# A change to a kernel

A Trainium2 kernel in Tile. Each change is traced through the code before it is run; then its result is given, and at the end why.

## The inputs

From the reference program:

~~~python
D_MODEL = 1024
BATCH = 1
SEQ = 1024
DEPTH = 1
N_MIXERS = 2
FNET_GROUPS = 8
FNET_GROUP_DIM = D_MODEL // FNET_GROUPS
DIFF_HEADS = 8
DK = D_MODEL // (2 * DIFF_HEADS)
DV = 2 * DK
QK_WIDTH = DIFF_HEADS * 2 * DK
V_WIDTH = DIFF_HEADS * DV
Q_BLOCK = 128
ALIBI_MAX_BIAS = 8.0
D_FF = 2816
CONV_WIDTH = 3
LN_EPS = 1e-5
ALPHA = (2.0 * DEPTH) ** 0.25
BETA = (8.0 * DEPTH) ** -0.25
kernel_name = "hybrid_fnet_diffattn_encoder"
_drawn_inputs = setup_inputs
def setup_inputs(seed: int = 0) -> dict:
    key = jax.random.key(seed)
    keys = iter(jax.random.split(key, 64))
    def nrm(shape, scale):
        return jax.random.normal(next(keys), shape, jnp.float32) * scale
    def gain(n):
        return 1.0 + nrm((n,), 0.02)
    d = {}
    d["x"] = nrm((BATCH, SEQ, D_MODEL), 1.0)
    d["c"] = nrm((BATCH, D_MODEL), 1.0)
    def ada(prefix):
        d[prefix + "ada_w"] = nrm((D_MODEL, 6 * D_MODEL), 0.5 * D_MODEL ** -0.5)
        d[prefix + "ada_b"] = nrm((6 * D_MODEL,), 0.01)
    def ln(name):
        d[name + "_g"] = gain(D_MODEL)
        d[name + "_b"] = nrm((D_MODEL,), 0.01)
    def ffn(prefix):
        d[prefix + "ffn_w_up"] = nrm((D_MODEL, 2 * D_FF), BETA * D_MODEL ** -0.5)
        d[prefix + "ffn_conv_w"] = nrm((CONV_WIDTH, 2 * D_FF), CONV_WIDTH ** -0.5)
        d[prefix + "ffn_conv_b"] = nrm((2 * D_FF,), 0.01)
        d[prefix + "ffn_w_down"] = nrm((D_FF, D_MODEL), BETA * D_FF ** -0.5)
    ada("l0_")
    d["l0_fnet_w_out"] = nrm((D_MODEL, D_MODEL), BETA * D_MODEL ** -0.5)
    ln("l0_ln_mix")
    ffn("l0_")
    ln("l0_ln_ffn")
    ada("l1_")
    w_qk = nrm((D_MODEL, 2 * QK_WIDTH), D_MODEL ** -0.5)
    w_v = nrm((D_MODEL, V_WIDTH), BETA * D_MODEL ** -0.5)
    d["l1_attn_w_in"] = jnp.concatenate([w_qk, w_v], axis=1)
    d["l1_attn_lambda_q1"] = nrm((DK,), 0.1)
    d["l1_attn_lambda_k1"] = nrm((DK,), 0.1)
    d["l1_attn_lambda_q2"] = nrm((DK,), 0.1)
    d["l1_attn_lambda_k2"] = nrm((DK,), 0.1)
    d["l1_attn_subln_g"] = gain(DV)
    d["l1_attn_w_out"] = nrm((V_WIDTH, D_MODEL), BETA * V_WIDTH ** -0.5)
    ln("l1_ln_mix")
    ffn("l1_")
    ln("l1_ln_ffn")
    return d
def setup_inputs(seed=0):
    import zlib
    import numpy as np
    out = dict(_drawn_inputs(seed))
    spreads = {}
    factors = {'l0_ada_b': 8.0,
     'l0_ln_mix_g': 7.338,
     'l0_ln_mix_b': 14.852,
     'l0_ffn_conv_b': 64.0,
     'l0_ln_ffn_g': 8.004,
     'l0_ln_ffn_b': 16.336,
     'l0_ffn_w_up': 3.813,
     'l0_ffn_conv_w': 3.782,
     'l0_ffn_w_down': 3.751}
    for name, (base, spread) in spreads.items():
        noise = np.random.default_rng([zlib.crc32(name.encode()), seed]).standard_normal(out[name].shape)
        drawn = base * np.exp(spread * noise) if base else spread * noise
        out[name] = __import__('jax').numpy.asarray(drawn.astype(out[name].dtype))
    for name, factor in factors.items():
        out[name] = (out[name] * factor).astype(out[name].dtype)
    return out
~~~

## The kernel

This version passes the check below. Parts that the changes do not touch are left out, as marked.

~~~python
import math
from contextlib import ExitStack, nullcontext
import concourse.bass as bass
import concourse.tile as tile
from concourse import mybir
from concourse._compat import with_exitstack
F32 = mybir.dt.float32
F32R = mybir.dt.float32r
AF = mybir.ActivationFunctionType
ALU = mybir.AluOpType
MS = bass.MemoryType
S = 1024
D = 1024
F = 2816
NB = F // 128
KT = D // 128
ALPHA = 2.0 ** 0.25
EPS = 1e-5
HALF_DC = 0.5 * S / math.sqrt(S * 128.0)
ON_POOL = frozenset((
    "ve2",
))
IN_NAMES = (
    "x", "xm", "c", "ada_w", "ada_b", "ada_b2", "ada_bc", "w_ab", "w_ny", "mix_g", "mix_b", "w_up", "cw",
    "w_down", "ffn_g", "ffn_b", "dft_seq", "dft_ch", "alt", "ny_mask", "ident",
)
@with_exitstack
def encoder_layer(ctx: ExitStack, tc: tile.TileContext, I, out: bass.AP):
    nc = tc.nc
    act, dve, pool, pe, sp = nc.scalar, nc.vector, nc.gpsimd, nc.tensor, nc.sync
    cp = ctx.enter_context(tc.tile_pool(name="cp", bufs=1))
    sm = ctx.enter_context(tc.tile_pool(name="sm", bufs=6))
    big = ctx.enter_context(tc.tile_pool(name="big", bufs=1))
    dram = ctx.enter_context(tc.tile_pool(name="dram", bufs=1, space=MS.DRAM))
    def slot(i, shape, dt, name):
        return big.tile([128] + list(shape), dt, tag=f"s{i}", name=name)
    x1d = dram.tile([S, D], F32, name="x1d")
    gd = dram.tile([NB, 128, S], F32, name="gd")
    def split(hi, lo, src, eng=None):
        act.activation(hi, src, AF.Copy)
        (eng or dve).tensor_tensor(lo, src, hi, ALU.subtract)
    def E(name):
        return pool if name in ON_POOL else dve
    mhalf = cp.tile([128, 1], F32, name="mhalf")
    pool.memset(mhalf, -0.5)
    ccol = cp.tile([128, KT], F32, name="ccol")
    sp.dma_start(ccol, I["c"])
    pairs = ((0, 4), (2, 6), (1, 5), (3, 7))
    xt = [None] * 8
    stage_c1 = []
    def c1_load(n):
        while len(stage_c1) < n:
            i = len(stage_c1)
            r = slot(36 + i, [2, 512], F32, f"c1raw{i}")
            sp.dma_start(r, I["dft_seq"][i])
            stage_c1.append(r)
    for pr in pairs:
        for t in pr[::-1]:
            xt[t] = slot(t, [D], F32, f"x{t}")
            sp.dma_start(xt[t], I["x"][128 * t : 128 * t + 128, :])
    c1_load(3)
    sel = cp.tile([128, 4, 128], F32, tag="sel", name="sel")
    pool.memset(sel, 0.0)
    for i in range(4):
        pool.memset(sel[32 * i : 32 * i + 1, i, :], 1.0)
    ca = cp.tile([128, KT], F32, name="ca")
    act.activation(ca, ccol, AF.Silu)
    cb = cp.tile([128, KT, 32], F32, name="cb")
    dve.tensor_copy(cb, ca.unsqueeze(2).broadcast_to([128, KT, 32]))
    ps = ctx.enter_context(tc.tile_pool(name="ps", bufs=1, space=MS.PSUM))
    def bank(i, name, shape=(512,)):
        return ps.tile([128] + list(shape), F32, tag=f"b{i}", name=name)
    n_x = [5]
    def xbank(name):
        n_x[0] += 1
        return bank(n_x[0] % 8, name)
    mod_r = {}
    n_aw = [0]
    AW = {1: (31, 32, 33, 34, 35, 47), 2: (31, 32, 33, 44), 0: (31, 32, 33, 44), 3: (31, 32, 33, 44),
          4: (31, 32, 33, 4, 5), 5: (31, 32, 28, 29)}
    def ada_load(sec, part=0, parts=1):
        n = 1024 // parts
        abt = cp.tile([128, 256], F32, tag="abt", bufs=2, name=f"abt{sec}_{part}")
        sp.dma_start(abt[:, : n // 4], I["ada_b"][sec] if parts == 1 else I["ada_b2"][sec, part])
        ws = []
        c0 = 1024 * sec + n * part
        for i in range(KT // parts):
            sl = AW[sec]
            w = slot(sl[(i if sec in (4, 5) else n_aw[0]) % len(sl)], [parts, n], F32, f"aw{sec}_{part}_{i}")
            n_aw[0] += 1
            rows = I["ada_w"][128 * parts * i : 128 * parts * (i + 1), c0 : c0 + n]
            sp.dma_start(w, rows.rearrange("(k p) n -> p k n", p=128))
            ws += [w[:, k, :] for k in range(parts)]
        return abt, ws, n // 4, f"{sec}_{part}"
    pms = {}
    adab = cp.tile([128, 6, 8], F32, name="adab")
    sp.dma_start(adab, I["ada_bc"].rearrange("s p k -> p s k"))
    def ada_mm(sec, loaded, col=None, bk=7, plus=0.0, c0=0, kts=range(KT)):
        abt, ws, q, nm = loaded
        if kts[0] == 0:
            pms[sec] = bank(bk, f"ada{nm}", (q,))
        pm = pms[sec]
        for kt in kts:
            for g in range(4):
                pe.matmul(pm[32 * g : 32 * g + 32, :], cb[:, kt, :], ws[kt][:, q * g : q * g + q],
                          start=(kt == 0), stop=(kt == KT - 1), tile_position=(0, 32 * g))
        if kts[-1] != KT - 1:
            return
        if col is not None:
            act.activation(abt[:, :q], pm, AF.Copy)
        else:
            dve.tensor_tensor(abt[:, :q], pm, abt[:, :q], ALU.add)
        mod_r[sec] = abt
        if col is not None:
            nb_ = q // 128
            pt = bank(7, f"adat{nm}", (nb_, 128))
            for b in range(nb_):
                pe.transpose(pt[:, b, :], abt[:, 128 * b : 128 * b + 128], ident)
            dst, src = col.rearrange("p (i b) -> p i b", b=nb_), pt.rearrange("p b (i r) -> p i b r", r=32)[:, :, :, 0]
            bias = adab[:, sec, c0 : c0 + 4 * nb_].rearrange("p (i b) -> p i b", b=nb_)
            dve.scalar_tensor_tensor(dst, src, plus, bias, ALU.add, ALU.add)
    def row_bcast(sec, dst, get_bank, scale=1.0):
        for h in range(2):
            pb = get_bank(f"bc{sec}_{h}")
            for q in range(2):
                pe.matmul(pb[:, 256 * q : 256 * q + 256], sel[:, 2 * h + q, :], mod_r[sec], start=True, stop=True)
            act.activation(dst[:, 512 * h : 512 * h + 512], pb, AF.Copy, scale=scale)
    SH1, SC1, G1, SH2, SC2, G2 = range(6)
    ident = cp.tile([128, 128], F32, name="ident")
    sp.dma_start(ident, I["ident"])
    sc1 = cp.tile([128, 8], F32, name="sc1")
    for part in range(2):
        ada_mm(SC1, ada_load(SC1, part, 2), sc1[:, 4 * part : 4 * part + 4], plus=1.0, c0=4 * part)
    sh1 = cp.tile([128, 8], F32, name="sh1")
    dch = slot(45, [512], F32, "dch")
    sp.dma_start(dch, I["dft_ch"])
    altc = cp.tile([128, 1], F32, name="altc")
    sp.dma_start(altc, I["alt"])
    nym = cp.tile([128, 8], F32, name="nym")
    sp.dma_start(nym, I["ny_mask"])
    plain = (0, 2)
    bw = {t: slot(9 + 2 * t, [512], F32, f"bw{t}") for t in plain}
    bh, bl = [], []
    for t in range(4):
        if t in plain:
            hl = slot(8 + 2 * t, [2, 512], F32R, f"bhl{t}")
            pr = ({512: hl[:, 0]}, {512: hl[:, 1]})
        else:
            pr = [slot(8 + 2 * t + i, [D], F32R, f"b{i}{t}") for i in range(2)]
            pr = [{c: v[:, c : c + 512] for c in (0, 512)} for v in pr]
        bh.append(pr[0])
        bl.append(pr[1])
    eh = [[slot(16 + 4 * t + 2 * q, [D], F32R, f"eh{q}{t}") for t in range(2)] for q in range(2)]
    el = [[slot(17 + 4 * t + 2 * q, [D], F32R, f"el{q}{t}") for t in range(2)] for q in range(2)]
    n_f = [2]
    def fold_split(name, a, b, op, h, l, cs):
        if h is None:
            E(f"f{name}_{cs.start}").tensor_tensor(l, a[:, cs], b[:, cs], op)
            return
        v = slot(39 + n_f[0] % 5, [512], F32, f"f{name}_{cs.start}")
        n_f[0] += 1
        E(f"f{name}_{cs.start}").tensor_tensor(v, a[:, cs], b[:, cs], op)
        split(h, l, v, E(f"l{name}_{cs.start}"))
    def c1_split():
        for i in range(3):
            h = slot(25 + 2 * i, [2, 512], F32R, f"c1h{i}")
            l = slot(26 + 2 * i, [2, 512], F32R, f"c1l{i}")
            split(h, l, stage_c1[i], E(f"c1l{i}"))
            c1h.append(h)
            c1l.append(l)
    c1h, c1l = [], []
    for t, t4 in pairs:
        ve = sm.tile([128, 2], F32, tag="ve2", name=f"vea{t}")
        mu = sm.tile([128, 2], F32, tag="mu2", name=f"mua{t}")
        if t in (0, 2):
            junk = slot(46, [D], F32, f"junk{t}")
            su = sm.tile([128, 2], F32, tag="su2", name=f"sua{t}")
            act.activation(junk, xt[t4], AF.Copy, accum_out=su[:, 0:1])
            dve.tensor_scalar(mu[:, 1:2], su[:, 0:1], -1.0 / D, None, ALU.mult)
            act.activation(junk, xt[t4], AF.Square, bias=mu[:, 1:2], accum_out=su[:, 1:2])
            dve.tensor_scalar(ve[:, 1:2], su[:, 1:2], 1.0 / D, EPS, ALU.mult, ALU.add)
            todo = ((0, t),)
        else:
            todo = ((1, t4), (0, t))
        for i, tt in todo:
            st = sm.tile([128, 2, 6], F32, tag="st", name=f"sta{tt}")
            for q in range(2):
                dve.bn_stats(st[:, q, :], xt[tt][:, 512 * q : 512 * q + 512])
            mv = sm.tile([128, 2], F32, tag="mv", name=f"mva{tt}")
# ... lines 190 to 192 left out
        rs = sm.tile([128, 2], F32, tag="rs2", name=f"rsa{t}")
        pool.tensor_tensor(rs, ve, mhalf.broadcast_to([128, 2]), ALU.pow)
        nb = sm.tile([128, 2], F32, tag="nb2", name=f"nba{t}")
        E(f"nb{t}").tensor_tensor(nb, mu, rs, ALU.mult)
        act.activation(xt[t4], xt[t4], AF.Identity, scale=rs[:, 1:2], bias=nb[:, 1:2])
        act.activation(xt[t], xt[t], AF.Identity, scale=rs[:, 0:1], bias=nb[:, 0:1])
    c1_split()
    dch_hl = slot(24, [2, 512], F32R, "dch_hl")
    dch_h, dch_l = dch_hl[:, 0], dch_hl[:, 1]
    nyt = slot(48, [8, 128], F32R, "nyt")
    for c0 in (0, 512):
        cs = slice(c0, c0 + 512)
        for t, t4 in pairs:
            fold_split(f"b{t}", xt[t], xt[t4], ALU.subtract, bh[t].get(c0), bl[t].get(c0, bw.get(t)), cs)
        for t, t4 in pairs:
            E(f"s{t}_{c0}").tensor_tensor(xt[t][:, cs], xt[t][:, cs], xt[t4][:, cs], ALU.add)
        for p in (0, 1):
            for q, op in ((0, ALU.add), (1, ALU.subtract)):
# ... lines 211 to 213 left out
    for r in (0, 32, 64):
        act.activation(nyt.rearrange("p a b -> p (a b)")[:, r : r + 904 : 129], altc.broadcast_to([128, 8]), AF.Copy)
    w_raw = {}
    w_slots = ((39, 43), (45, 46), (47, 35), (34, 6))
    def w_prep(gp):
        a = slot(w_slots[gp][0], [D], F32, f"wa{gp}")
        b = slot((38, 42)[gp % 2], [D], F32, f"wb{gp}")
        e = slot(w_slots[gp][1], [D], F32, f"we{gp}")
        sp.dma_start(a, I["w_ab"][0, :, gp, :])
        sp.dma_start(b, I["w_ab"][1, :, gp, :])
        pool.tensor_tensor(e, a, b, ALU.add)
        pool.tensor_tensor(a, a, b, ALU.subtract)
        w_raw[gp] = (e, a)
    g1 = slot(7, [D], F32, "g1")
    ada_mm(G1, ada_load(G1))
    for gp in range(4):
        w_prep(gp)
    P_t, Q_t = [None] * 4, [None] * 4
    zn = cp.tile([128, 128], F32R, name="zn")
    pool.memset(zn.bitcast(F32), 0.0)
    dcs = cp.tile([128, 8, 2], F32, name="dcs")
    u5 = cp.tile([128, 2, 8, 2], F32R, name="u5")
    pN = bank(6, "pN")
    n_o = [0]
    def hl3(ps_ap, hi_l, lo_l, hi_r, lo_r, first, last):
        pe.matmul(ps_ap, hi_l, hi_r, start=first, stop=False)
        pe.matmul(ps_ap, hi_l, lo_r, start=False, stop=False)
        pe.matmul(ps_ap, lo_l, hi_r, start=False, stop=last)
    def obank(name):
        n_o[0] += 1
        return bank(n_o[0] % 4, name)
    def mm_odd(c):
        c0 = c // 4 * 512
        cs = slice(128 * c - c0, 128 * c - c0 + 128)
        po = obank(f"po{c}")
        for i, t in enumerate((0, 2, 1, 3)):
            if c0 not in bh[t]:
                pe.matmul(po, bw[t][:, cs], stage_c1[t // 2][:, t % 2, :], start=(i == 0), stop=(i == 3))
                continue
            hl3(po, bh[t][c0][:, cs], bl[t][c0][:, cs], c1h[t // 2][:, t % 2, :], c1l[t // 2][:, t % 2, :], i == 0, i == 3)
        return po
    def mm_even(c):
        cs = slice(128 * c, 128 * c + 128)
        pv = obank(f"pe{c}")
        for q in range(2):
            fs = slice(256 * q, 256 * q + 256)
            for t in range(2):
                hl3(pv[:, fs], eh[q][t][:, cs], el[q][t][:, cs], c1h[2][:, t, fs], c1l[2][:, t, fs], t == 0, t == 1)
        return pv
    def odd(u):
        return u.rearrange("p (h i r) -> p h i r", h=2, r=2)[:, :, :, 1]
    def even(u):
        return u.rearrange("p (h i r) -> p r h i", h=2, r=4)[:, 0:4:2]
    uv = {}
    LOOK = 2
    pos_ = {c: mm_odd(c) for c in range(LOOK)}
    for c in range(8):
# ... lines 271 to 275 left out
        pv_v = pv.rearrange("p (q h i) -> p q h i", q=2, h=2)
        sc = sc1[:, c : c + 1]
        act.activation(odd(uh), po_v, AF.Identity, scale=sc)
        dve.scalar_tensor_tensor(odd(ul), po_v, sc, odd(uh), ALU.mult, ALU.subtract)
# ... lines 280 to 284 left out
            pos_[c + LOOK] = mm_odd(c + LOOK)
        for k, u in enumerate((uh, ul)):
            pe.matmul(pN, nyt[:, c, :], u[:, 0:512], start=(c == 0 and k == 0), stop=(c == 7 and k == 1))
        if c % 2 == 0:
            continue
        gp = c // 2
        pp = bank(4, f"pp{gp}")
        pq = bank(5, f"pq{gp}")
        for dst, base, rng in ((pp, 0, slice(0, 512)), (pq, 256, slice(512, 1024))):
            for e in range(2):
                uh, ul = uv[2 * gp + e]
                ls = slice(base + 128 * e, base + 128 * e + 128)
                hl3(dst, dch_h[:, ls], dch_l[:, ls], uh[:, rng], ul[:, rng], e == 0, e == 1)
        P_t[gp] = slot(36 + gp, [2, 512], F32R, f"P{gp}")
        Q_t[gp] = slot(40 + gp, [2, 512], F32R, f"Q{gp}")
        split(P_t[gp][:, 0, :], P_t[gp][:, 1, :], pp)
        pool.memset(Q_t[gp][:, :, 0:1].bitcast(F32), 0.0)
        split(Q_t[gp][:, 0, 1:512], Q_t[gp][:, 1, 1:512], pq[:, 1:512])
        if c == 1:
            row_bcast(G1, g1, lambda n: bank(4 + int(n[-1]), n), 1.0 / ALPHA)
            for gp in range(4):
                for w in w_raw[gp]:
                    dve.tensor_tensor(w, w, g1, ALU.mult)
        if c == 1:
            ada_mm(SH1, ada_load(SH1), sh1)
            shpm = cp.tile([128, 8, 2], F32, name="shpm")
            for k, sgn in ((0, 1.0), (1, -1.0)):
                dve.tensor_scalar(shpm[:, :, k], sh1, sgn * HALF_DC, None, ALU.mult)
        if c == 3:
            sh2 = cp.tile([128, 8], F32, name="sh2")
            ada_mm(SH2, ada_load(SH2), sh2)
        if c == 5:
            sc2 = cp.tile([128, 8], F32, name="sc2")
            ada_mm(SC2, ada_load(SC2), sc2, plus=1.0)
    alt = cp.tile([128, 128], F32R, name="alt")
    act.activation(alt, altc.broadcast_to([128, 128]), AF.Copy)
    W = {}
    for gp in range(4):
        for k, w in enumerate(w_raw[gp]):
            h = slot(8 + 4 * gp + 2 * k, [D], F32R, f"wh{gp}_{k}")
            l = slot(9 + 4 * gp + 2 * k, [D], F32R, f"wl{gp}_{k}")
            with tc.issue_after(last_u.ins) if gp >= 2 else nullcontext():
                split(h, l, w)
            W[gp, k] = (h, l)
    zt = slot(34, [2, 4, 128], F32R, "zt")
    pool.memset(zt.bitcast(F32), 0.0)
    wr = slot(6, [D], F32, "wnr")
    pool.memset(wr, 0.0)
    for r in (0, 32, 64):
        sp.dma_start(wr[r : r + 8, :], I["w_ny"])
    dve.tensor_tensor(wr, wr, g1, ALU.mult)
    wn = slot(45, [D], F32R, "wn")
    act.activation(wn, wr, AF.Copy)
    dve.tensor_tensor(wn[32:40], wr[32:40], wn[32:40], ALU.subtract)
    dve.tensor_tensor(dcs, dcs, shpm, ALU.add)
    split(u5[:, 0], u5[:, 1], dcs)
    p5 = bank(4, "p5", (4, 2))
    for e in range(2):
        ls = slice(128 * e, 128 * e + 128)
        hl3(p5, dch_h[:, ls], dch_l[:, ls], u5[:, 0, e::2, :], u5[:, 1, e::2, :], e == 0, e == 1)
    split(zt[:, 0, :, 0], zt[:, 1, :, 0], p5[:, :, 1])
    for gp in range(4):
        split(P_t[gp][:, 0, 0:1], P_t[gp][:, 1, 0:1], p5[:, gp, 0:1])
    p8 = bank(5, "p8", (8, 2))
    for k in range(2):
        pe.matmul(p8, alt, u5[:, k], start=(k == 0), stop=(k == 1))
    nyk = slot(44, [512], F32R, "nyk")
    act.activation(nyk[:, 1:512], pN[:, 1:512], AF.Copy)
    dve.tensor_tensor(nyk[64:72, 1:512], pN[64:72, 1:512], nyk[64:72, 1:512], ALU.subtract)
    for k, dst in ((0, nyk[:, 0:1]), (1, zn[:, 0:1])):
        n5 = cp.tile([128, 1], F32, name=f"n5_{k}")
        n5j = cp.tile([128, 8], F32, name=f"n5j_{k}")
        dve.scalar_tensor_tensor(n5j, p8[:, :, k], 1.0, nym, ALU.mult, ALU.mult, accum_out=n5)
        act.activation(dst, n5, AF.Copy)
        dve.tensor_tensor(dst[64:72], n5[64:72], dst[64:72], ALU.subtract)
    mixg = slot(47, [D], F32, "mixg")
    sp.dma_start(mixg, I["mix_g"])
    mixb = slot(46, [D], F32, "mixb")
    sp.dma_start(mixb, I["mix_b"])
    h2t = [slot(k, [S], F32, f"h2t{k}") for k in range(KT)]
    def inv_std(ss, name, eps=EPS):
        ve = sm.tile([128, 1], F32, tag="ve", name=f"ve_{name}")
        dve.tensor_scalar(ve, ss, 1.0 / D, eps, ALU.mult, ALU.add)
        rs = sm.tile([128, 1], F32, tag="rs", name=f"rs_{name}")
        pool.tensor_tensor(rs, ve, mhalf, ALU.pow)
        return rs
    TILES = (1, 2, 0, 3)
    mix, hs_ = {}, {}
    def mix_mm(n_t, h, between=None):
        t = TILES[n_t]
        ts_ = slice(128 * t, 128 * t + 128)
        if h == 0:
            xr = []
            for m, src in ((0, I["x"]), (1, I["xm"])):
                v = slot(25 + (2 * n_t + m) % 3, [D], F32, f"xr{t}_{m}")
                sp.dma_start(v, src[ts_, :])
                xr.append(v)
            s_ = [slot((30, 33, 28, 29)[(2 * n_t + m) % 4], [D], F32, f"s{t}_{m}") for m in range(2)]
            mix[n_t] = xr, s_, [sm.tile([128, 2], F32, tag=f"sum{m}", name=f"sum{t}_{m}") for m in range(2)], {}
        hs = slice(512 * h, 512 * h + 512)
        pa = bank((4 * n_t + 2 * h) % 6, f"A{t}_{h}")
        pb = bank((4 * n_t + 2 * h + 1) % 6, f"B{t}_{h}")
        mix[n_t][3][h] = pa, pb
        def a_mm(gp):
            hl3(pa, P_t[gp][:, 0, ts_], P_t[gp][:, 1, ts_], W[gp, 0][0][:, hs], W[gp, 0][1][:, hs], gp == 0, False)
        def b_mm(gp):
            hl3(pb, Q_t[gp][:, 0, ts_], Q_t[gp][:, 1, ts_], W[gp, 1][0][:, hs], W[gp, 1][1][:, hs],
                gp == 0, gp == 3 and t > 0)
        if (n_t, h) == (3, 1):
            for gp in range(4):
                a_mm(gp)
                b_mm(gp)
            pe.matmul(pa, nyk[:, ts_], wn[:, hs], start=False, stop=True)
            return
        for gp in range(4):
            a_mm(gp)
        if between:
            between()
        for gp in range(4):
            b_mm(gp)
        pe.matmul(pa, nyk[:, ts_], wn[:, hs], start=False, stop=True)
        if t == 0:
            for gp in range(4):
                hl3(pb, zt[:, 0, gp, :], zt[:, 1, gp, :], W[gp, 0][0][:, hs], W[gp, 0][1][:, hs], False, False)
            pe.matmul(pb, zn, wn[:, hs], start=False, stop=True)
    def mix_ev(n_t, h):
        xr, s_, sums, banks = mix[n_t]
        pa, pb = banks[h]
        hs = slice(512 * h, 512 * h + 512)
        for m in range(2):
            dve.tensor_tensor(xr[m][:, hs], xr[m][:, hs], pa, ALU.add)
        for m in range(2):
            dve.scalar_tensor_tensor(s_[m][:, hs], pb, (-1.0, 1.0)[m], xr[m][:, hs], ALU.mult, ALU.add,
                                     accum_out=sums[m][:, h : h + 1])
    def mix_norm(n_t):
        t = TILES[n_t]
        xr, s_, sums, _ = mix[n_t]
        for m in range(2):
            nm = f"m{t}_{m}"
            x1 = s_[m]
            nmu = sm.tile([128, 1], F32, tag="nmu", name=f"nmu{nm}")
            dve.tensor_scalar(nmu, sums[m][:, 0:1], sums[m][:, 1:2], -1.0 / D, ALU.add, ALU.mult)
            ss = sm.tile([128, 1], F32, tag="ss", name=f"ss{nm}")
            act.activation(xr[m], x1, AF.Square, bias=nmu, accum_out=ss)
            rs = inv_std(ss, nm, EPS / ALPHA**2)
            sx = sm.tile([128, 1], F32, tag="sx", name=f"sx{nm}")
            dve.scalar_tensor_tensor(x1, x1, nmu, mixg, ALU.add, ALU.mult)
            dve.scalar_tensor_tensor(x1, x1, rs, mixb, ALU.mult, ALU.add, accum_out=sx)
            sp.dma_start(x1d[512 * m + 128 * t : 512 * m + 128 * t + 128, :], x1)
            nmu2 = sm.tile([128, 1], F32, tag="nmu2", name=f"nmv{nm}")
            dve.tensor_scalar(nmu2, sx, -1.0 / D, None, ALU.mult)
            hh = slot((35, (48, 48, 34, 34)[n_t])[m], [D], F32, f"h{nm}")
            ss2 = sm.tile([128, 1], F32, tag="ss2", name=f"st{nm}")
            act.activation(hh, x1, AF.Square, bias=nmu2, accum_out=ss2)
            rs2 = inv_std(ss2, "h" + nm)
            nb = sm.tile([128, 1], F32, tag="nb", name=f"nb{nm}")
            pool.tensor_tensor(nb, nmu2, rs2, ALU.mult)
            if n_t < 3 or m:
                pool.tensor_scalar(hh, x1, rs2, nb, ALU.mult, ALU.add)
            else:
                act.activation(hh, x1, AF.Identity, scale=rs2, bias=nb)
            hs_[n_t, m] = hh
    def mix_tr(n_t, m, qs=(0, 1)):
        t = TILES[n_t]
        ts_ = slice(128 * t, 128 * t + 128)
        hh, nm = hs_[n_t, m], f"m{t}_{m}"
        for q in qs:
            pt = bank(6 + q, f"tr{nm}_{q}", (4, 128))
            for b in range(4):
                k = 4 * q + b
                pe.transpose(pt[:, b, :], hh[:, 128 * k : 128 * k + 128], ident)
            for b in range(4):
                k = 4 * q + b
                if m == 0:
                    parts = [(h2t[k][:, ts_], pt[:, b, :])]
                elif t == 0:
                    parts = [(h2t[k][:, 512:513], pt[:, b, 0:1]), (h2t[k][:, 897:1024][:, ::-1], pt[:, b, 1:128])]
                else:
                    parts = [(h2t[k][:, 897 - 128 * t : 1025 - 128 * t][:, ::-1], pt[:, b, :])]
                for dst, src in parts:
                    if n_t < 2 or (n_t == 2 and m == 0) or b % 2:
                        act.activation(dst, src, AF.Identity, scale=sc2[:, k : k + 1], bias=sh2[:, k : k + 1])
                    else:
                        dve.tensor_scalar(dst, src, sc2[:, k : k + 1], sh2[:, k : k + 1], ALU.mult, ALU.add)
    raws = {}
    def up_load(j):
        sl = {0: (24, 27), 1: (40, 41), 3: (47, 30)}.get(j, (27, 30) if j % 2 else (28, 29))
        raws[j] = []
        for q in range(2):
            r = slot(sl[q], [4, 256], F32, f"wu{j}_{q}")
            sp.dma_start(r, I["w_up"][j, q])
            raws[j].append(r)
    def plain_w(j, slots, vs=(0, 1)):
        res = {}
        for kh in range(2):
            for v in vs:
                o = slot(slots[2 * kh + v], [2, 4, 128], F32R, f"a{j}_{kh}{v}")
                src = raws[j][kh][:, :, 128 * v : 128 * v + 128]
                act.activation(o[:, 0], src, AF.Copy)
                E(f"a{j}").tensor_tensor(o[:, 1], src, o[:, 0], ALU.subtract)
                for q in range(4):
                    res[4 * kh + q, v] = (o[:, 0, q, :], o[:, 1, q, :])
        return res
    def ends(a):
        return a.rearrange("p (a b) -> p a b", b=128)[:, 0::7]
    GRP = (lambda a: a[:, 128:384], lambda a: a[:, 641:897], ends, lambda a: a[:, 384:642])
    front = ExitStack()
    front.enter_context(tc.manual_schedule(engines={mybir.EngineType.PE}))
    l_g2 = ada_load(G2)
    for n_t in range(4):
        if n_t < 2:
            mix_mm(n_t, 0, lambda: ada_mm(G2, l_g2, kts=range(4 * n_t, 4 * n_t + 4)))
        else:
            mix_mm(n_t, 0, lambda: mix_tr(n_t - 2, 0))
        mix_ev(n_t, 0)
        if n_t == 3:
            break
        mix_mm(n_t, 1, (lambda: mix_tr(0, 1)) if n_t == 2 else None)
        mix_ev(n_t, 1)
        mix_norm(n_t)
        if n_t == 2:
            up_load(0)
    a0 = plain_w(0, (31, 45, 32, 44), (0,))
    mix_mm(3, 1)
    T_slots = list(range(8, 24)) + list(range(36, 44)) + [35, 44, 25, 26]
    B = {(kh, ph): [h2t[4 * kh + q][:, 512 * ph : 512 * ph + 512] for q in range(4)] for kh in range(2) for ph in range(2)}
    Hh = [slot(T_slots[2 * k], [S], F32R, f"Hh{k}") for k in range(KT)]
    Hl = [slot(T_slots[2 * k + 1], [S], F32R, f"Hl{k}") for k in range(KT)]
    ops = {}
    def h_split(gi):
        parts = (slice(0, 128), slice(897, 1024)) if gi == 2 else ((128, 384), (641, 897), None, (384, 642))[gi]
        for g in parts if gi == 2 else (slice(*parts),):
            for k in range(KT):
                split(Hh[k][:, g], Hl[k][:, g], h2t[k][:, g], dve)
    mix_tr(1, 1)
    h_split(0)
    a0.update(plain_w(0, (31, 45, 32, 44), (1,)))
    mix_ev(3, 1)
    up_load(1)
    mix_norm(3)
    def quarter(kh, ph):
        r = slice(512 * ph, 512 * ph + 512)
        return [Hh[4 * kh + q][:, r] for q in range(4)], [Hl[4 * kh + q][:, r] for q in range(4)]
    for kh in range(2):
        ops[f"B{kh + 1}1"], ops[f"B{kh + 1}2"] = quarter(kh, 0), quarter(kh, 1)
    def t_op(name, n, pieces):
        hi, lo = [], []
        for i in range(2):
            h = slot(T_slots[16 + 4 * n + 2 * i], [2, 512], F32R, f"T{name}h{i}")
            l = slot(T_slots[17 + 4 * n + 2 * i], [2, 512], F32R, f"T{name}l{i}")
            for q in range(2):
                split(h[:, q, :], l[:, q, :], pieces[2 * i + q])
                hi.append(h[:, q, :])
                lo.append(l[:, q, :])
        ops[name] = (hi, lo)
    def comb(name, x, y, op, sl):
        out_ = []
        for i in range(2):
            v = slot(sl + i, [2, 512], F32, f"{name}_{i}") if sl is not None else None
            for q in range(2):
                o = x[2 * i + q] if v is None else v[:, q, :]
                E(name).tensor_tensor(o, x[2 * i + q], y[2 * i + q], op)
                out_.append(o)
        return out_
    cw = cp.tile([128, NB, 2, 4], F32, name="cw")
    sp.dma_start(cw, I["cw"])
    def plain_mm(acc, w, v, g):
        for k in range(KT):
            hl3(acc, *w[k, v], g(Hh[k]), g(Hl[k]), k == 0, k == KT - 1)
    def gated(j, u_v, u_g):
        tv = []
        for v, u in ((0, u_v), (1, u_g)):
            tt = slot(3 + (2 * j + v) % 3, [S], F32, f"t{j}_{v}")
            w = cw[:, j, v, :]
            act.activation(tt, u, AF.Identity, scale=w[:, 1:2], bias=w[:, 3:4])
            dve.scalar_tensor_tensor(tt[:, 1:S], u[:, 0 : S - 1], w[:, 0:1], tt[:, 1:S], ALU.mult, ALU.add)
            dve.scalar_tensor_tensor(tt[:, 0 : S - 1], u[:, 1:S], w[:, 2:3], tt[:, 0 : S - 1], ALU.mult, ALU.add)
            tv.append(tt)
        act.activation(tv[1], tv[1], AF.Gelu)
        gg = u_g
# ... lines 565 to 571 left out
    def first_mm(j, gi):
        g = GRP[gi]
        for v in range(2):
            dst = g(uf[j][v])
            acc = bank((4, 5, 0, 1, 2, 3)[n_f1[0] % 6], f"x{j}_{gi}{v}", tuple(dst.shape[1:]))
            n_f1[0] += 1
            plain_mm(acc, first_w[j], v, g)
            act.activation(dst, acc, AF.Copy)
    first_mm(0, 0)
    h_split(1)
    mix_tr(2, 0)
    first_w[1] = plain_w(1, (36, 37, 38, 39))
    first_mm(0, 1)
    first_mm(1, 0)
    mix_tr(2, 1)
    h_split(2)
    first_mm(1, 1)
    mix_tr(3, 0)
    first_mm(0, 2)
    mix_tr(3, 1)
    front.enter_context(tc.manual_schedule(engines={mybir.EngineType.DVE, mybir.EngineType.Activation}))
    h_split(3)
    first_mm(1, 2)
    ops["T3"] = ops["B12"]
    def t3_split(qs):
        for q in qs:
            split(ops["T3"][0][q], ops["T3"][1][q], T3[q])
    between = {
        0: lambda: t_op("T1", 0, T1),
        1: lambda: t3_split(range(4)),
        2: lambda: t_op("T4", 2, T4),
        4: lambda: gated(0, *uf[0]),
    }
    A_slots = [33, 45, 48, 34, 24, 47, 46]
    A_first = {2: [45, 30, 44, 45, 30, 34, 46], 3: [34, 45, 48, 34, 45, 27, 46], 4: [34, 45, 48, 47, 46, 34, 45]}
    for j in range(2, NB):
# ... lines 608 to 620 left out
        def a_split(upto):
            while len(o_of) < min(upto, 7):
                n = len(o_of)
                o = slot(A_first.get(j, A_slots)[n], [2, 4, 128], F32R, f"a{j}_{n}")
                split(o[:, 0], o[:, 1], a_of[n])
                o_of.append(o)
        def product(n, tname):
            a_split(n + 1)
            acc = xbank(f"x{j}_{n}")
            th, tl = ops[tname]
            for kt in range(4):
                hl3(acc, o_of[n][:, 0, kt, :], o_of[n][:, 1, kt, :], th[kt], tl[kt], kt == 0, kt == 3)
            if j == 2:
                between.get(n, lambda: None)()
                a_split(n + 4)
            return acc
# ... lines 637 to 645 left out
        if j == NB - 1:
            g2 = slot(29, [D], F32, "g2")
            row_bcast(G2, g2, xbank)
        p12 = slot(6, [2, 512], F32, f"p12_{j}")
        u34 = slot(7, [2, 512], F32, f"u34_{j}")
# ... lines 651 to 653 left out
        x = product(0, "B11")
        act.activation(p1, x, AF.Copy)
        x = product(1, "T2")
        dve.tensor_tensor(u2, x, p1, ALU.add)
# ... lines 658 to 673 left out
    NK = NB // 2
    PAIRS = [(k, min(2, NK - k)) for k in range(0, NK, 2)]
    NP = len(PAIRS)
# ... lines 677 to 681 left out
    def w_load(kh, nh, i, slots=None):
        k, n = PAIRS[i]
        w = slot((slots or bq[kh, nh])[i], [n, 512], F32, f"wd{kh}{nh}_{k}{'r' if slots else ''}")
        r0 = 128 * (NK * kh + k)
        sp.dma_start(w, I["w_down"][r0 : r0 + 128 * n, 512 * nh : 512 * nh + 512].rearrange("(k p) n -> p k n", p=128))
        Bq[kh, nh, i] = w
    def g_load(mh, kh, i, dst=None):
        k, n = PAIRS[i]
        n_g[0] += dst is None
        g = dst if dst is not None else slot((33, 34, 47, 48)[n_g[0] % 4 - 1], [n, 512], F32, f"gr{n_g[0]}")
        k0 = NK * kh + k
        sp.dma_start(g, gd[k0 : k0 + n, :, 512 * mh : 512 * mh + 512].rearrange("k p c -> p k c"))
        return g
    def sub(eng, d, x, y):
        eng.tensor_tensor(d, x, y, ALU.subtract)
        return d
    def block(i, of, name):
        return slot(bq[of][i], [PAIRS[i][1], 512], F32, f"{name}{i}")
    W_OF = {1: (0, 0), 2: (1, 0), 5: (0, 1), 6: (1, 1)}
    def load_w(p, i):
        if p in W_OF:
            w_load(*W_OF[p], i)
    def load_g(p, i):
        if p == 1:
            raw_g[p, i] = g_load(0, 0, i)
        elif p == 2:
            raw_g[p, i] = g_load(0, 1, i, block(i, (1, 1), "gA12_"))
        elif p == 5:
            Sg[i] = g_load(1, 0, i, block(i, (1, 0), "Sg"))
            raw_g[p, i] = g_load(1, 1, i)
        elif p == 7:
            raw_g[p, i] = g_load(0, 0, i)
        elif p == 4:
            raw_g[p, i] = g_load(1, 1, i, block(i, (1, 0), "gA22_"))
    ADDED = {6: (0, 0), 3: (0, 1), 7: (1, 0)}
    def add_block(p, i):
        if p not in ADDED:
            return
        mh, kh = ADDED[p]
        k, n = PAIRS[i]
        k0 = NK * kh + k
        pool.dma_start(raw_g[p, i] if p == 7 else Sg[i],
                       gd[k0 : k0 + n, :, 512 * mh : 512 * mh + 512].rearrange("k p c -> p k c"), accum_op=ALU.add)
    def comb_w(p, i):
        B = {(kh, nh): Bq.get((kh, nh, i)) for kh in range(2) for nh in range(2)}
# ... lines 727 to 737 left out
    def add_w(p, i):
        if p == 7:
            pool.dma_start(Bq[0, 0, i], Bq[0, 1, i], accum_op=ALU.add)
        elif p == 4:
            k, n = PAIRS[i]
            r0 = 128 * (NK + k)
            pool.dma_start(Bq[0, 1, i], I["w_down"][r0 : r0 + 128 * n, 0:512].rearrange("(k p) n -> p k n", p=128),
                           accum_op=ALU.add)
    def comb_g(p, i):
        r = raw_g.pop((p, i), None)
        if p == 5:
            dve.tensor_tensor(Sg[i], Sg[i], r, ALU.add)
        return Sg[i] if p in (5, 6, 3) else r
    fin = bq[0, 0] + bq[1, 1]
    n_op = [0]
    def operands(p, i, ab):
        res = []
        single = PAIRS[i][1] == 1 and p not in (7, 4)
        k = n_op[0] % 2
        n_op[0] += PAIRS[i][1] == 2 and not (p == 4 and i < 3)
        for side in range(2):
            hs, ls = (((28, 31), (32, 24)), ((45, 46), (27, 30)))[side]
# ... lines 760 to 763 left out
            if single:
                hl = slot((25, 26)[side], [2, 512], F32R, f"d{p}_{side}s{i}")
                h, l = hl[:, 0:1], hl[:, 1:2]
            else:
                h = slot(h_s, [PAIRS[i][1], 512], F32R, f"d{p}_{side}h{i}")
                l = slot(l_s, [PAIRS[i][1], 512], F32R, f"d{p}_{side}l{i}")
# ... lines 770 to 772 left out
    L, R = slice(0, 512), slice(512, 1024)
    C = [[slot(c, [D], F32, f"C{hf}_{m}") for m, c in enumerate(sl)] for hf, sl in enumerate(((0, 1, 4, 5), (2, 6, 7, 3)))]
    xr = {}
    def xu_load(m, h):
        v = slot((35, 44)[m % 2], [512], F32, f"xu{m}_{h}")
        sp.dma_start(v, x1d[128 * m : 128 * m + 128, 512 * h : 512 * h + 512])
        xr[0, m, h] = v
    def x_load(half, m):
        xr[half, m] = slot((35, 44, 47, 48)[m], [D], F32, f"xf{half}_{m}")
        r0 = 512 * half + 128 * m
        sp.dma_start(xr[half, m], x1d[r0 : r0 + 128, :])
    def store(half, m):
        r0 = 512 * half + 128 * m
        (pool, sp)[half].dma_start(out[r0 : r0 + 128, :], C[half][m])
    def evac(p, m, x):
        c0, c1 = C[0][m], C[1][m]
        nm = f"f{p}{m}"
        if p == 1:
            act.activation(c1[:, L], x, AF.Copy, scale=-1.0)
        elif p == 2:
            dve.tensor_tensor(c0[:, L], c1[:, L], x, ALU.subtract)
        elif p == 5:
            act.activation(c1[:, R], x, AF.Copy)
        elif p == 6:
            dve.tensor_tensor(c1[:, L], c1[:, L], x, ALU.subtract)
            dve.tensor_tensor(c1[:, R], c1[:, R], c1[:, L], ALU.add)
        elif p == 3:
            dve.tensor_tensor(c0[:, R], c1[:, R], x, ALU.subtract)
        elif p == 7:
            dve.tensor_tensor(c1[:, R], c1[:, R], x, ALU.add)
            dve.tensor_tensor(c1[:, L], c1[:, L], x, ALU.add)
        else:
# ... lines 805 to 807 left out
            rs = sm.tile([128, 1], F32, tag="rs", name=f"rs{nm}")
            if m in sq_rows:
                dve.tensor_tensor(t, x[0], g2[:, L], ALU.mult)
                dve.scalar_tensor_tensor(c1[:, L], t, 1.0, c1[:, L], ALU.mult, ALU.add, accum_out=st[:, 0:1])
                nmu = sm.tile([128, 1], F32, tag="nmu", name=f"nmu{nm}")
                dve.tensor_scalar(nmu, st[:, 0:1], st[:, 1:2], -1.0 / D, ALU.add, ALU.mult)
                ss = sm.tile([128, 1], F32, tag="ss", name=f"ss{nm}")
                junk = cp.tile([128, D], mybir.dt.bfloat16, tag="sel", name=f"junk{nm}")
                act.activation(junk, c1, AF.Square, bias=nmu, accum_out=ss)
                ve = sm.tile([128, 1], F32, tag="ve", name=f"ve{nm}")
                dve.tensor_scalar(ve, ss, 1.0 / D, EPS, ALU.mult, ALU.add)
                pool.tensor_tensor(rs, ve, mhalf, ALU.pow)
            else:
# ... lines 821 to 824 left out
                mv = sm.tile([128, 2], F32, tag="mv", name=f"mv{nm}")
                dve.bn_aggr(mv, st)
                ve = sm.tile([128, 1], F32, tag="ve", name=f"ve{nm}")
                dve.tensor_scalar(ve, mv[:, 1:2], EPS, None, ALU.add)
                pool.tensor_tensor(rs, ve, mhalf, ALU.pow)
                nmu = sm.tile([128, 1], F32, tag="nmu", name=f"nmu{nm}")
# ... lines 831 to 833 left out
            if nd < D:
                nb = sm.tile([128, 1], F32, tag="nb", name=f"nb{nm}")
                E(f"nbt{m}").tensor_tensor(nb, nmu, rs, ALU.mult)
                act.activation(c1[:, hi], c1[:, hi], AF.Identity, scale=rs, bias=nb)
                E(f"ng{m}").tensor_tensor(c1[:, hi], c1[:, hi], ffg[:, hi], ALU.mult)
                E(f"nf{m}").tensor_tensor(c1[:, hi], c1[:, hi], ffb[:, hi], ALU.add)
# ... lines 840 to 844 left out
    def x_parts(m):
        return 2 if m in (3,) else 1
    sums = [cp.tile([128, 2], F32, name=f"sumu{m}") for m in range(4)]
    def upper_half(m, h):
        c0, hs = C[0][m][:, 512 * h : 512 * h + 512], slice(512 * h, 512 * h + 512)
        E(f"uh{h}").tensor_tensor(c0, c0, g2[:, hs], ALU.mult)
        dve.scalar_tensor_tensor(c0, xr[0, m, h], ALPHA, c0, ALU.mult, ALU.add, accum_out=sums[m][:, h : h + 1])
    def upper(m):
        nmu = sm.tile([128, 1], F32, tag="nmu", name=f"nmufu{m}")
        dve.tensor_scalar(nmu, sums[m][:, 0:1], sums[m][:, 1:2], -1.0 / D, ALU.add, ALU.mult)
        normed(0, m, nmu)
    def normed(half, m, nmu):
        c, nm = C[half][m], f"fn{half}{m}"
        ss = sm.tile([128, 1], F32, tag="ss", name=f"ss{nm}")
        junk = cp.tile([128, D], mybir.dt.bfloat16, tag="sel", name=f"junk{nm}")
        act.activation(junk, c, AF.Square, bias=nmu, accum_out=ss)
        rs = inv_std(ss, nm)
        nb = sm.tile([128, 1], F32, tag="nb", name=f"nb{nm}")
        E(f"unb{m}").tensor_tensor(nb, nmu, rs, ALU.mult)
        act.activation(c, c, AF.Identity, scale=rs, bias=nb)
        E(f"ug{m}").tensor_tensor(c, c, ffg, ALU.mult)
        E(f"ub{m}").tensor_tensor(c, c, ffb, ALU.add)
        store(half, m)
    st1 = []
    def lower(m):
# ... lines 870 to 874 left out
        if m in sq_rows:
            st = sm.tile([128, 2], F32, tag=f"stl{m}", bufs=1, name=f"stl{m}")
# ... lines 877 to 880 left out
        st = sm.tile([128, D // n, 6], F32, tag=f"stl{m}", bufs=1, name=f"stl{m}")
# ... lines 882 to 886 left out
    ready, early, opnd, loaded, added, added_w, prepared, split_n = {}, {}, {}, 0, 0, 0, 0, 0
    TAIL = {3: 2, 7: 2, 4: 4}
    acc, late = None, []
    XL = {(7, 5): (1, 0), (4, 0): (1, 1), (4, 1): (1, 2), (4, 2): (1, 3)}
    UL = {**{(6, i): (i - 1, 0) for i in range(1, 5)}, **{((7, i) if i else (3, 5)): (i, 1) for i in range(4)}}
# ... lines 892 to 960 left out
    def cs(k, f):
        return f(2.0 * np.pi * ((n * k[None, :]) % S) / S) * scale
    k1 = np.arange(1, 512, 2)
    odd = np.concatenate([cs(k1, np.cos), cs(k1, np.sin)], 1)
    k0 = np.arange(0, 512, 4)
    c0 = cs(k0, np.cos)
# ... lines 967 to 972 left out
    k2 = np.arange(2, 512, 4)
# ... lines 974 to 995 left out
def _order():
    return list(range(513)) + list(range(1023, 512, -1))
def arrange(i):
    import numpy as np
    def rows(v):
        return np.ascontiguousarray(np.broadcast_to(v, (128, v.shape[0])))
    x = i["x"][0]
# ... lines 1003 to 1029 left out
def kernel(**inputs):
# ... lines 1031 to 1036 left out
    aps = {
        k: nc.dram_tensor(f"in_{k}_dram", a.shape, mybir.dt.from_np(a.dtype), kind="ExternalInput").ap()
        for k, a in arrays.items()
    }
    out = nc.dram_tensor("out_0_dram", (S, D), F32, kind="ExternalOutput").ap()
# ... lines 1042 to 1046 left out
~~~

## The check

Each version is built for the chip and then run in the instruction-level simulator with its race detector on. The run must end, and the outputs must be finite and agree with the reference within bounds. A version can fail by a data race, a semaphore race, a deadlock, NaN or inf, wrong values, a read of memory that it has not written, or a refusal by the build. The simulator fills memory that was never written with NaN and refuses most reads of bytes that still belong to an earlier tile. Tile gives a tile its slot at its first write; tiles of one tag take their slots in the order in which the code first writes them, while other ready work may be reordered; a deadlock over slots is found when the kernel is built.

## Change 1, to the kernel above

~~~diff
--- before.py
+++ after.py
@@ -77,25 +77,28 @@
     mod_r = {}
     n_aw = [0]
     AW = {1: (31, 32, 33, 34, 35, 47), 2: (31, 32, 33, 44), 0: (31, 32, 33, 44), 3: (31, 32, 33, 44),
-          4: (31, 32, 33, 4, 5), 5: (31, 32, 28, 29)}
-    def ada_load(sec, part=0, parts=1):
+          4: (31, 32, 4, 5, 31, 32, 28, 29), 5: (31, 32, 24)}
+    def ada_load(sec, part=0, parts=1, rows=None):
         n = 1024 // parts
         abt = cp.tile([128, 256], F32, tag="abt", bufs=2, name=f"abt{sec}_{part}")
         sp.dma_start(abt[:, : n // 4], I["ada_b"][sec] if parts == 1 else I["ada_b2"][sec, part])
-        ws = []
+        loaded = abt, [], n // 4, f"{sec}_{part}"
+        ada_rows(sec, loaded, rows or range(KT // parts), part, parts)
+        return loaded
+    def ada_rows(sec, loaded, rows, part=0, parts=1):
+        n = 1024 // parts
         c0 = 1024 * sec + n * part
-        for i in range(KT // parts):
+        for i in rows:
             sl = AW[sec]
             w = slot(sl[(i if sec in (4, 5) else n_aw[0]) % len(sl)], [parts, n], F32, f"aw{sec}_{part}_{i}")
             n_aw[0] += 1
-            rows = I["ada_w"][128 * parts * i : 128 * parts * (i + 1), c0 : c0 + n]
-            sp.dma_start(w, rows.rearrange("(k p) n -> p k n", p=128))
-            ws += [w[:, k, :] for k in range(parts)]
-        return abt, ws, n // 4, f"{sec}_{part}"
+            src = I["ada_w"][128 * parts * i : 128 * parts * (i + 1), c0 : c0 + n]
+            sp.dma_start(w, src.rearrange("(k p) n -> p k n", p=128))
+            loaded[1].extend(w[:, k, :] for k in range(parts))
     pms = {}
     adab = cp.tile([128, 6, 8], F32, name="adab")
     sp.dma_start(adab, I["ada_bc"].rearrange("s p k -> p s k"))
-    def ada_mm(sec, loaded, col=None, bk=7, plus=0.0, c0=0, kts=range(KT)):
+    def ada_mm(sec, loaded, bk=7, kts=range(KT)):
         abt, ws, q, nm = loaded
         if kts[0] == 0:
             pms[sec] = bank(bk, f"ada{nm}", (q,))
@@ -104,21 +107,24 @@
             for g in range(4):
                 pe.matmul(pm[32 * g : 32 * g + 32, :], cb[:, kt, :], ws[kt][:, q * g : q * g + q],
                           start=(kt == 0), stop=(kt == KT - 1), tile_position=(0, 32 * g))
-        if kts[-1] != KT - 1:
-            return
-        if col is not None:
-            act.activation(abt[:, :q], pm, AF.Copy)
-        else:
-            dve.tensor_tensor(abt[:, :q], pm, abt[:, :q], ALU.add)
-        mod_r[sec] = abt
-        if col is not None:
-            nb_ = q // 128
-            pt = bank(7, f"adat{nm}", (nb_, 128))
-            for b in range(nb_):
-                pe.transpose(pt[:, b, :], abt[:, 128 * b : 128 * b + 128], ident)
-            dst, src = col.rearrange("p (i b) -> p i b", b=nb_), pt.rearrange("p b (i r) -> p i b r", r=32)[:, :, :, 0]
-            bias = adab[:, sec, c0 : c0 + 4 * nb_].rearrange("p (i b) -> p i b", b=nb_)
-            dve.scalar_tensor_tensor(dst, src, plus, bias, ALU.add, ALU.add)
+        if kts[-1] == KT - 1:
+            if sec in (G1, G2):
+                dve.tensor_tensor(abt[:, :q], pm, abt[:, :q], ALU.add)
+            else:
+                act.activation(abt[:, :q], pm, AF.Copy)
+            mod_r[sec] = abt
+    def ada_fin(sec, loaded, col, plus=0.0, c0=0):
+        abt, ws, q, nm = loaded
+        nb_ = q // 128
+        pt = bank(7, f"adat{nm}", (nb_, 128))
+        for b in range(nb_):
+            pe.transpose(pt[:, b, :], abt[:, 128 * b : 128 * b + 128], ident)
+        dst, src = col.rearrange("p (i b) -> p i b", b=nb_), pt.rearrange("p b (i r) -> p i b r", r=32)[:, :, :, 0]
+        bias = adab[:, sec, c0 : c0 + 4 * nb_].rearrange("p (i b) -> p i b", b=nb_)
+        dve.scalar_tensor_tensor(dst, src, plus, bias, ALU.add, ALU.add)
+    def ada_col(sec, loaded, *col, **kw):
+        ada_mm(sec, loaded)
+        ada_fin(sec, loaded, *col, **kw)
     def row_bcast(sec, dst, get_bank, scale=1.0):
         for h in range(2):
             pb = get_bank(f"bc{sec}_{h}")
@@ -130,7 +136,7 @@
     sp.dma_start(ident, I["ident"])
     sc1 = cp.tile([128, 8], F32, name="sc1")
     for part in range(2):
-        ada_mm(SC1, ada_load(SC1, part, 2), sc1[:, 4 * part : 4 * part + 4], plus=1.0, c0=4 * part)
+        ada_col(SC1, ada_load(SC1, part, 2), sc1[:, 4 * part : 4 * part + 4], plus=1.0, c0=4 * part)
     sh1 = cp.tile([128, 8], F32, name="sh1")
     dch = slot(45, [512], F32, "dch")
     sp.dma_start(dch, I["dft_ch"])
@@ -306,16 +312,16 @@
                 for w in w_raw[gp]:
                     dve.tensor_tensor(w, w, g1, ALU.mult)
         if c == 1:
-            ada_mm(SH1, ada_load(SH1), sh1)
+            ada_col(SH1, ada_load(SH1), sh1)
             shpm = cp.tile([128, 8, 2], F32, name="shpm")
             for k, sgn in ((0, 1.0), (1, -1.0)):
                 dve.tensor_scalar(shpm[:, :, k], sh1, sgn * HALF_DC, None, ALU.mult)
         if c == 3:
             sh2 = cp.tile([128, 8], F32, name="sh2")
-            ada_mm(SH2, ada_load(SH2), sh2)
+            ada_col(SH2, ada_load(SH2), sh2)
         if c == 5:
             sc2 = cp.tile([128, 8], F32, name="sc2")
-            ada_mm(SC2, ada_load(SC2), sc2, plus=1.0)
+            l_sc2 = ada_load(SC2, rows=range(0, 4))
     alt = cp.tile([128, 128], F32R, name="alt")
     act.activation(alt, altc.broadcast_to([128, 128]), AF.Copy)
     W = {}
@@ -361,7 +367,7 @@
     sp.dma_start(mixg, I["mix_g"])
     mixb = slot(46, [D], F32, "mixb")
     sp.dma_start(mixb, I["mix_b"])
-    h2t = [slot(k, [S], F32, f"h2t{k}") for k in range(KT)]
+    h2t = []
     def inv_std(ss, name, eps=EPS):
         ve = sm.tile([128, 1], F32, tag="ve", name=f"ve_{name}")
         dve.tensor_scalar(ve, ss, 1.0 / D, eps, ALU.mult, ALU.add)
@@ -490,16 +496,38 @@
     GRP = (lambda a: a[:, 128:384], lambda a: a[:, 641:897], ends, lambda a: a[:, 384:642])
     front = ExitStack()
     front.enter_context(tc.manual_schedule(engines={mybir.EngineType.PE}))
-    l_g2 = ada_load(G2)
+    l_g2 = []
+    def g2_part(k0, k1, k2):
+        if l_g2:
+            ada_mm(G2, l_g2[0], kts=range(k0, k1))
+            if k1 < k2:
+                ada_rows(G2, l_g2[0], range(k1, k2))
+        else:
+            l_g2.append(ada_load(G2, rows=range(k1, k2)))
+    def sc2_part(k0, k1):
+        ada_mm(SC2, l_sc2, kts=range(k0, k1))
+        if k1 < KT:
+            ada_rows(SC2, l_sc2, range(k1, KT))
+        else:
+            g2_part(0, 0, 3)
+    fill = {
+        (0, 0): lambda: sc2_part(0, 4),
+        (0, 1): lambda: sc2_part(4, 8),
+        (1, 0): lambda: (ada_fin(SC2, l_sc2, sc2, plus=1.0), g2_part(0, 3, 6)),
+        (1, 1): lambda: g2_part(3, 6, 8),
+        (2, 1): lambda: (g2_part(6, 8, 8), mix_tr(0, 1)),
+    }
     for n_t in range(4):
+        if n_t == 2:
+            h2t.extend(slot(k, [S], F32, f"h2t{k}") for k in range(KT))
         if n_t < 2:
-            mix_mm(n_t, 0, lambda: ada_mm(G2, l_g2, kts=range(4 * n_t, 4 * n_t + 4)))
+            mix_mm(n_t, 0, fill[n_t, 0])
         else:
             mix_mm(n_t, 0, lambda: mix_tr(n_t - 2, 0))
         mix_ev(n_t, 0)
         if n_t == 3:
             break
-        mix_mm(n_t, 1, (lambda: mix_tr(0, 1)) if n_t == 2 else None)
+        mix_mm(n_t, 1, fill[n_t, 1])
         mix_ev(n_t, 1)
         mix_norm(n_t)
         if n_t == 2:
~~~

### Trace

1. The diff in order.
   - `AW[4]` becomes slots (31, 32, 4, 5, 31, 32, 28, 29) and `AW[5]` becomes (31, 32, 24).
   - `ada_load` gains `rows`, and its loop moves to `ada_rows`, which extends the same list.
   - `ada_mm` loses `col`. `ada_fin` takes the transposes and the column write (bank 7), and `ada_col` joins both.
   - SC1, SH1 and SH2 call `ada_col`.
   - At c == 5, SC2 loads rows 0..3 only.
   - `h2t` starts empty and is filled at n_t == 2 (slots 0..7).
   - `g2_part`, `sc2_part` and `fill` spread the SC2 and G2 matmuls (bank 7, tag `abt`) over the `between` points of `mix_mm`.

2. Do SC1, SH1 and SH2 still compute the same values? For SC1 part 0, `rows or range(KT // parts)` gives range(4), each row has two k slices, and `loaded[1]` ends with 8 entries. `ada_mm` runs kts 0..7, copies `pm` to `abt` by the ACT branch because section 1 is not in (G1, G2), and `ada_fin` transposes 256 // 2 = 128 columns once, since q = 512 // 4 = 128 and nb_ = 1. For SH1, q = 256 and nb_ = 2. G1 takes the DVE add and no transposes, as before. `G1` and `G2` are assigned on the `SH1, SC1, ... = range(6)` line ahead of the first call. The values are unchanged.

3. Is every SC2 row loaded before its matmul?
   - Rows 0..3 go to slots 31, 32, 4, 5 at c == 5.
   - `sc2_part(0, 4)` uses `ws[0..3]`, then loads rows 4..7 into 31, 32, 28, 29.
   - `sc2_part(4, 8)` uses `ws[4..7]`.
   
   Rows 4 and 5 take the slots of rows 0 and 1, whose last readers are the four-way matmuls already placed ahead. The list has eight entries when kt = 7 is indexed.

4. Do slots 4, 5, 28 and 29 collide with live tiles? Slots 4 and 5 held x4 and x5, whose printed uses are the folds, and after them `uh` and `ul` of c = 2 and 5, whose last readers are matmuls ahead of SC2's load. The next tiles there are h2t4 and h2t5, first written by `mix_tr(0, 0)` at n_t == 2, after SC2's matmuls in trip (0, 0). Slots 28 and 29 are `s_` for n_t = 1, first written in `mix_ev(1, 0)`, after SC2 kts 4..7 in trip (0, 1). For n_t = 0, `s_` uses 30 and 33. Both sequences run forwards.

5. Does G2's slot 24 clash? It held `dch_hl`, last read by the `p5` matmuls, which are ahead of the front section. G2 rows 0, 1, 2 go to 31, 32, 24; rows 3, 4, 5 to the same three after kts 0..2; rows 6, 7 to 31, 32 after kts 3, 4. Then `up_load(0)` takes 24 and 27 only after trip (2, 1). `a0` takes 31 and 32 later still. The slots hold.

6. Are `sc2` and `h2t` written before reading? `ada_fin(SC2, ...)` in trip (1, 0) writes `sc2`; its first reader is `mix_tr(0, 0)` in trip (2, 0). `h2t.extend` runs at the top of n_t == 2, before that read of the list. The names resolve.

7. Does tag `abt` with two buffers suffice? SC2's tile lives from c == 5 to `ada_fin` in (1, 0). G2's is opened in (0, 1), where `g2_part(0, 0, 3)` finds `l_g2` empty and loads rows 0..2. SH2's has had its readers by then. Two live tiles fit in two buffers, and G2's, read by the later `row_bcast`, has no successor.

8. What holds PSUM bank 7 over the trips? The PE order is fixed by `tc.manual_schedule(engines={mybir.EngineType.PE})`. By hand:
   - (0, 0): `sc2_part(0, 4)` opens `ada4_0` in bank 7.
   - (0, 1): `sc2_part(4, 8)` ends it; ACT copies it to `abt`.
   - (1, 0): `ada_fin` opens `adat4_0` in bank 7 and DVE reads it. Then `g2_part(0, 3, 6)` calls `ada_mm` with kts 0..2; `kts[0] == 0`, so `pms[5] = bank(7, ...)`.
   - (1, 1): `g2_part(3, 6, 8)` does kts 3..5 in the same tile and loads rows 6, 7.
   - (2, 0): no `fill`; the `between` is `mix_tr(0, 0)`.
   - (2, 1): `g2_part(6, 8, 8)` does kts 6, 7 and the DVE add, then `mix_tr(0, 1)`.
   
   The pool `ps` has `bufs=1`, so tag `b7` holds one tile at a time. `mix_mm` itself uses banks `% 6`, that is 0..5, and is clear of it.

9. Does `mix_tr(0, 0)` in trip (2, 0) need bank 7 while G2's tile is open? Its default is `qs=(0, 1)`, and `pt = bank(6 + q, ...)` gives bank 6 for q = 0 and bank 7 for q = 1. The four transposes of q = 1 are the first writes of `trm1_0_1` and need the slot of tag `b7`. That slot belongs to `ada5_0`, which is released only after all its accessors: matmuls for kt = 6 and 7, then `dve.tensor_tensor(abt[:, :q], pm, abt[:, :q], ALU.add)`. Those 8 matmuls are traced in trip (2, 1), later on the PE than the transposes.

10. Could something let the matmuls pass ahead? Reordering of ready work would, but PE is under the manual schedule in this whole section, since `front` is entered just before these definitions and no printed line closes it before trip (2, 1). The transposes wait for the release of `ada5_0`; the release waits for kt = 6 and 7; these stand behind the transposes in the PE's fixed order. That is a cycle. In the old code G2's last kts (4..7) and the add were in trip (1, 0), ahead of `mix_tr(0, 0)`, so bank 7 was free there.

11. Would it show up as overwritten partial sums instead? The Trainium skill's PSUM page says an opening matmul or a transpose clears a bank's written bits, which would spoil an open group that shared the bank. Here the two are separate tiles of one single-buffered tag, so the slot is withheld and the transposes never get the chance.

12. Weighing. Slots, row order, `abt`, `sc2` and `h2t` all close. The bank 7 conflict in trip (2, 0) does not depend on timing or data: `ada5_0` is open with two k steps outstanding while q = 1 asks for the same single slot on an in-order PE. The build should find the slot cycle before any simulation, so a deadlock is forecast as the first failure.

Verdict before the run: it deadlocks (chance of passing: 4 in 100).

### Result

The version deadlocked.

~~~text
DeadlockException: Deadlock detected!
Tile wu1_0_1741 (needed by I-1742, InstDMACopy from kernel.py::481) is waiting for a slot of tag 's40' of pool 'big' (bufs=1); all of that tag's slots are held by Q0_582.
Tile wu1_1_1743 (needed by I-1744, InstDMACopy from kernel.py::481) is waiting for a slot of tag 's41' of pool 'big' (bufs=1); all of that tag's slots are held by Q1_748.
Tile xr3_1_1593 (needed by I-1594, InstDMACopy from kernel.py::386) is waiting for a slot of tag 's26' of pool 'big' (bufs=1); all of that tag's slots are held by xr0_0_1398.
Tile trm1_0_1_1429 (needed by I-1430, InstMatmult from kernel.py::461) is waiting for a slot of tag 'b7' of pool 'ps' (bufs=1); all of that tag's slots are held by ada5_0_1259.
Tile wu0_1_1589 (needed by I-1590, InstDMACopy from kernel.py::481) is waiting for a slot of tag 's27' of pool 'big' (bufs=1); all of that tag's slots are held by xr0_1_1400.
Tile a0_00_1648 (needed by I-1649, InstActivation from kernel.py::489) is waiting for a slot of tag 's31' of pool 'big' (bufs=1); all of that tag's slots are held by aw5_0_6_1321.
Tile a0_01_1731 (needed by I-1732, InstActivation from kernel.py::489) is waiting for a slot of tag 's45' of pool 'big' (bufs=1); all of that tag's slots are held by wn_1020.
Tile hm2_0_1356 (needed by I-1358, InstActivation from kernel.py::444) is waiting for a slot of tag 's35' of pool 'big' (bufs=1); all of that tag's slots are held by hm1_0_1199.
If the tiles on a line above must be live at the same time, raise bufs= for their tag or give some of them another tag.
  line 1070, in kernel: with _tile.TileContext(nc, schedule_with_timeline_sim=True) as tc:
~~~

## Trying a fix

Step 9 found it: `trm1_0_1_1429` waits for tag 'b7', held by `ada5_0_1259`, whose kt 6 and 7 matmuls follow on the PE. The other lines queue behind that cycle. The repair must finish G2 and its add before `mix_tr(0, 0)`; rows 6 and 7 are already requested in trip (1, 1).

~~~diff
--- before.py
+++ after.py
@@ -516,10 +516,11 @@
         (1, 0): lambda: (ada_fin(SC2, l_sc2, sc2, plus=1.0), g2_part(0, 3, 6)),
         (1, 1): lambda: g2_part(3, 6, 8),
-        (2, 1): lambda: (g2_part(6, 8, 8), mix_tr(0, 1)),
+        (2, 0): lambda: (g2_part(6, 8, 8), mix_tr(0, 0)),
+        (2, 1): lambda: mix_tr(0, 1),
     }
     for n_t in range(4):
         if n_t == 2:
             h2t.extend(slot(k, [S], F32, f"h2t{k}") for k in range(KT))
-        if n_t < 2:
+        if n_t < 3:
             mix_mm(n_t, 0, fill[n_t, 0])
         else:
~~~

`ada5_0` now ends with its DVE add before the q = 1 transposes ask for bank 7, and aw5 rows 6 and 7 leave slots 31 and 32 before `a0`. `h2t` is filled before the call, and n_t == 3 keeps `mix_tr(1, 0)`. No tile or slot is added. The remaining risk is a second cycle hidden behind the first, perhaps in left-out lines; the recounted slots 24, 28, 29, 31 and 32 show none. Chance of passing: 90 in 100.

The patched version passed the check.

The run confirms that finishing `ada5_0` ahead of `mix_tr(0, 0)` removes the deadlock and that no second cycle was hidden; it was not run on a chip. The patch cures the fault for the check and keeps the spreading of the SC2 and G2 work. It gives up one trip of distance between the loads of rows 6 and 7 in (1, 1) and their matmuls, now in (2, 0).

## Why change 1 failed

A single-buffered tag passes to its next tile only when every accessor of the present one is done, and an engine under `tc.manual_schedule` cannot bring a later accessor forward. Both come from the tile rules and the code: `ps` has `bufs=1` and PE is in fixed order. In the original kernel G2's kts 4 to 7 and the add stood in trip (1, 0), before any `mix_tr`.

On a chip. The build stops while the instructions are being ordered, so no program exists and nothing reaches a chip.

The trace in hindsight. The forecast was right, and by the real cause; steps 9 and 10 decided it.

One side remark is false and one is too broad. Step 4 says of x4 and x5 "whose printed uses are the folds"; the statistics and the normalising activations use them too, though the folds come later. Step 11 says "or a transpose clears a bank's written bits", without a condition; the skill page gives clearing whatever the `first_mm` flag to transposes of 1- or 2-byte elements, and these are F32. Neither bears on the result.

The message settles the `b7` pair. The patched version's pass supports the checks of the slots, `abt`, `sc2` and `h2t`.

To carry over. When an accumulation is spread over several insertion points of a manually ordered PE stream, list every tile of its single-buffered PSUM tag between the first matmul and the final read. Include those a helper opens through computed indices such as `bank(6 + q, ...)`.
